# A change to a kernel

A Trainium2 kernel in raw Bass. Each change is traced through the code before it is run; then its result is given, and at the end why.

## The inputs

From the reference program:

~~~python
D_MODEL = 1024
BATCH = 1
SEQ = 128
DEPTH = 2
DEC_BATCH = 1
DEC_SEQ = 128
PAST_LEN = 128
GRID_W = 64
HEAD_DIM = 64
ROPE_THETA = 10000.0
ROPE_FREQS = HEAD_DIM // 4
Q_BLOCK = 128
RMS_EPS = 1e-6
N_EVEN = (DEPTH + 1) // 2
N_ODD = DEPTH // 2
A_Q_HEADS = 8
A_KV_HEADS = 2
A_GROUP = A_Q_HEADS // A_KV_HEADS
B_HEADS = 4
B_V_DIM = 2 * HEAD_DIM
A_Q_W = A_Q_HEADS * HEAD_DIM
A_KV_W = A_KV_HEADS * HEAD_DIM
B_QK_W = B_HEADS * 2 * HEAD_DIM
B_V_W = B_HEADS * B_V_DIM
AB_IN = A_Q_W + 2 * A_KV_W + 2 * B_QK_W + B_V_W
AB_OUT = A_Q_W + B_V_W
AB_SPLITS = (A_Q_W, A_Q_W + A_KV_W, A_Q_W + 2 * A_KV_W, A_Q_W + 2 * A_KV_W + B_QK_W,
             A_Q_W + 2 * A_KV_W + 2 * B_QK_W)
C_HEADS = 16
C_WIDTH = C_HEADS * HEAD_DIM
NA_ROWS = 8
NA_COLS = 16
N_EXPERTS = 16
N_GROUPS = 4
EXPERTS_PER_GROUP = N_EXPERTS // N_GROUPS
TOP_K = 2
D_EXPERT = 1024
kernel_name = 'hybrid_diffusion_prefix_step'
F32 = jnp.float32
~~~

The reference program's inputs, by name, type and shape:

~~~text
x_prompt: float32 [1, 128, 1024]
x_sample: float32 [1, 128, 1024]
cache_a_k: float32 [1, 1, 128, 2, 64]
cache_a_v: float32 [1, 1, 128, 2, 64]
cache_b_k: float32 [1, 1, 128, 4, 2, 64]
cache_b_v: float32 [1, 1, 128, 4, 128]
cache_c_k: float32 [1, 1, 128, 16, 64]
cache_c_v: float32 [1, 1, 128, 16, 64]
c: float32 [1, 1024]
c_ctx: float32 [1024]
w_mod: float32 [2, 1024, 6144]
b_mod: float32 [2, 6144]
norm_mix: float32 [2, 1024]
norm_ffn: float32 [2, 1024]
w_in_ab: float32 [1, 1024, 2304]
w_out_ab: float32 [1, 1024, 1024]
a_q_norm: float32 [1, 64]
a_k_norm: float32 [1, 64]
b_q_norm: float32 [1, 64]
b_k_norm: float32 [1, 64]
lam_q1: float32 [1, 64]
lam_k1: float32 [1, 64]
lam_q2: float32 [1, 64]
lam_k2: float32 [1, 64]
b_subln: float32 [1, 128]
w_in_c: float32 [1, 1024, 3072]
w_out_c: float32 [1, 1024, 1024]
c_q_norm: float32 [1, 64]
c_k_norm: float32 [1, 64]
c_rpb: float32 [1, 16, 15, 31]
w_router: float32 [1024, 16]
b_router: float32 [16]
w_gate: float32 [2, 16, 1024, 1024]
w_up: float32 [2, 16, 1024, 1024]
w_down: float32 [2, 16, 1024, 1024]
~~~

## The kernel

This version passes the check below. Parts that the changes do not touch are left out, as marked.

~~~python
import numpy as np
import concourse.bass as bass
from concourse import mybir
from contextlib import ExitStack
F32 = mybir.dt.float32
I32 = mybir.dt.int32
ALU = mybir.AluOpType
ACT = mybir.ActivationFunctionType
AX = mybir.AxisListType
D = 1024
P = 128
DC = D // P
TT = 2
LAYERS = 2
HD = 64
# ... lines 16 to 25 left out
UC = 512
SLOTS = 6
# ... lines 28 to 30 left out
MOE_UNITS = 12
GC = 4 * UC
AHEAD = 4
OUTSIDE = AHEAD + 2
# ... lines 35 to 44 left out
def constants():
# ... lines 46 to 66 left out
    for half, pos in enumerate((np.arange(P) // GRID_W, np.arange(P) % GRID_W)):
        angle = pos.astype(np.float32)[:, None] * freq.astype(np.float32)[None, :]
        for part, sign in ((0, -1.0), (1, 1.0)):
            at = half * 32 + part * 16
# ... lines 71 to 143 left out
def psum_jobs():
    names = [("vecT",), ("bT",)]
    for l in range(LAYERS):
# ... lines 147 to 177 left out
def build(nc, a):
    ctx = ExitStack()
    with ctx:
        def sb(name, shape, dt=F32):
            return ctx.enter_context(nc.sbuf_tensor(name, shape, dt))
        def sem(name):
            return ctx.enter_context(nc.semaphore(name))
        ring = [sb(f"ring{i}", [P, DC, UC]) for i in range(SLOTS)]
        flat = [r[:, :, :].rearrange("p c n -> p (c n)") for r in ring]
        rows4 = [r.rearrange("p (c n) -> p c n", c=4) for r in flat]
        rows2 = [r.rearrange("p (c n) -> p c n", c=2) for r in flat]
        x = sb("x", [P, TT, D])
# ... lines 190 to 192 left out
        gates = sb("gates", [P, LAYERS, UC])
# ... lines 194 to 200 left out
        modc = sb("modc", [P, LAYERS, 4, TT, DC])
        gain = sb("gain", [P, 6, HD])
        early = sb("early", [P, UC])
# ... lines 204 to 212 left out
        sco = sb("sco", [P, TT, NE])
        sel = sb("sel", [P, TT, NE])
        cmp = sb("cmp", [P, 128])
        cmq = sb("cmq", [P, 128])
        top = sb("top", [P, TT, NE])
        gsum = sb("gsum", [P, TT * NG])
        chosen = sb("chosen", [P, TT, NE])
        gate = sb("gate", [P, TT, NE])
        st2 = sb("st2", [P, 4])
        cnt = sb("cnt", [P, 4])
        cnt8 = sb("cnt8", [P, TT * NG])
        rounds = sb("rounds", [P, 1], I32)
        slot_of = sb("slot_of", [P, TT, NE])
        SLOT_COLS = ROUNDS_MAX * NE + 2
        slot_t = sb("slot_t", [P, TT, SLOT_COLS])
        gate_t = sb("gate_t", [P, TT, SLOT_COLS])
        bank = [ctx.enter_context(nc.psum_tensor(f"bank{i}", [P, 512], F32)) for i in range(8)]
        sums_bank = bank[0]
        def K(name):
            at, n = CONST[name]
            return const[:, at:at + n]
        lamv = early[:, 0:256].rearrange("p (i d) -> p i d", i=4)
        lamw = early[:, 256:384].rearrange("p (i d) -> p i d", i=2)
        subg = early[:, 384:512]
        qkv = [work[:, 3072 * t:3072 * (t + 1)] for t in range(TT)]
        cache = work[:, 6144:8192]
        QT = work[:, 8192:9216].rearrange("p (c q) -> p c q", c=8)
        KT = work[:, 9216:11264].rearrange("p (c k) -> p c k", c=8)
        PR = work[:, 11264:13312].rearrange("p (b h k) -> p b h k", b=2, h=4)
        PTs = work[:, 13312:15360].rearrange("p (b h q) -> p b h q", b=2, h=8)
        rot = work[:, 11264:13312]
        vecs, bvec = work[0:6, 13312:13312 + D], work[0:12, 13312 + D:13312 + 2 * D]
        bias = gbuf[:, :, :].rearrange("p c n -> p (c n)").rearrange("p (h k) -> p h k", h=16)
        def xn(kind, t):
            if kind:
                return tmp[:, :, :].rearrange("p u n -> p (u n)")
            return work[:, 11264 + D * t:11264 + D * (t + 1)]
        def oT(l, t, c, n=1):
            at = 3072 * t + P * c + (2304 - 4 * P if l == 0 and c >= 4 else 0)
            return work[:, at:at + n * P]
        ahead = [work[:, at:at + 4 * D].rearrange("p (c n) -> p c n", c=4) for at in (7168, 3072)]
        def kept_rows(e, c, j):
            if e == 0:
                at = (1024, 2048, 14080, 0)[c] + UC * j
                return spare[:, UC * j:UC * (j + 1)] if c == 3 else work[:, at:at + UC]
            return (gbuf[:, 2 + j, :], gbuf[:, j, :], tmp[:, j, :], (early, m4)[j][:, :])[c]
        y = work[:, 1024:3072].rearrange("p (t d) -> p t d", t=2)
        hT_flat = hT[:, :, :].rearrange("p c n -> p (c n)")
        hgT = hT_flat[:, 0:1024].rearrange("p (c s) -> p c s", c=8)
        hidT = hT_flat[:, 1024:2048].rearrange("p (c s) -> p c s", c=8)
        sg = work[:, 0:1024]
        hid = sg
        yd = work[:, 14080:15104]
        def htok(t):
            return work[:, 12288 - D * t:13312 - D * t]
        pick = work[:, 13312:13568].rearrange("p (t s) -> p t s", t=2)
        gpick = work[:, 13568:13824].rearrange("p (t s) -> p t s", t=2)
        GT = work[:, 13824:14080].rearrange("p (t q) -> p t q", t=2)
        filled = sem("bank_filled")
        emptied = {"act": sem("bank_emptied_act"), "dve": sem("bank_emptied_dve")}
        last_mod = [sem(f"last_first_mod_loaded{r}") for r in range(2)]
        dense_ld = [sem(f"dense_loaded{i}") for i in range(SLOTS)]
# ... lines 275 to 280 stand in the diff
        ld_x = [sem(f"ld_x{t}") for t in range(TT)]
        ld_cache = [sem(f"ld_cache{l}") for l in range(LAYERS)]
        ld_bias = sem("ld_bias")
        turns = sem("turns")
        out_kv = [sem(f"out_kv{l}") for l in range(LAYERS)]
        out_y = sem("out_y")
        cleared = sem("cleared")
        sig_ready, cond_ready, lam_dot, lam_exp, lam_ready = (
            sem(n) for n in ("sig_ready", "cond_ready", "lam_dot", "lam_exp", "lam_ready"))
        gate_spread = [sem(f"gate_spread{t}") for t in range(TT)]
        gates_out = sem("gates_out")
        gate_rows = nc.dram_tensor("gate_rows", (LAYERS, TT, D), F32, kind="Internal").ap()
        mod_used, mod_emptied, mod_ready, gates_taken = (
            sem(n) for n in ("mod_used", "mod_emptied", "mod_ready", "gates_taken"))
        half_squares = sem("half_squares")
        power_asked, power_taken = sem("power_asked"), sem("power_taken")
        ssq_ready, xn_ready, x_ready = sem("ssq_ready"), sem("xn_ready"), sem("x_ready")
        copied, squares, normed, bias_masked = sem("qkv_copied"), sem("squares"), sem("qk_normed"), sem("bias_masked")
        max_ready, shared, o_ready = (sem(n) for n in ("max_ready", "probs_shared", "o_ready"))
        logit_max, mask_ready, rounds_ready = (sem(n) for n in ("logit_max", "mask_ready", "rounds_ready"))
# ... lines 301 to 307 stand in the diff
            powers["norm", l, 0, 1], powers["norm", l, 0, 0] = ss[:, 1:2], ss[:, 0:1]
            powers["qk", l, 1], powers["qk", l, 0] = hss[:, 32:32 + n], hss[:, 0:n]
            if l == 0:
                powers["sub", 0, 1], powers["sub", 0, 0] = hss[:, 32:36], hss[:, 32:36]
            powers["norm", l, 1, 1], powers["norm", l, 1, 0] = ss[:, 1:2], ss[:, 0:1]
        jobs = [j for j in psum_jobs() if j]
        number = {name: k for k, (name, _) in enumerate(jobs)}
        engine_of = dict(jobs)
        done_at, seen = {}, {"act": 0, "dve": 0}
        for name, eng in jobs:
            seen[eng] += 1
            done_at[name] = seen[eng]
        one, other = ("modT", 0, 0), ("hT", 0, 0, 1, 1)
        done_at[one], done_at[other] = done_at[other], done_at[one]
        after_loop, k = set(), 0
        for j in psum_jobs():
            if j is None:
                after_loop.update(range(k, k + 7))
            else:
                k += 1
        units = dense_units(0) + dense_units(1)
        N0 = len(dense_units(0))
        unit_no = {u: i for i, u in enumerate(units)}
        def dense_slot(g):
            return (g if g < N0 else g - OUTSIDE) % SLOTS
        MOE_AT = [N0 % SLOTS, dense_slot(len(units))]
        projected = [("qkv", l, u, t) for l in range(LAYERS)
                     for name, _ in jobs if name[0:2] == ("qkv", l) for u, t in [name[2:]] if squared_cols(l, u)]
        def ring_turn(n, k):
            if n == 0:
                return k if k < SLOTS else None if k < SLOTS + AHEAD else k - AHEAD
            return MOE_UNITS - AHEAD + k if k < 4 else None if k < 6 else MOE_UNITS - OUTSIDE + k
        def used(n, k):
            if isinstance(n, int):
                return SLOTS + OUTSIDE + ring_turn(n, k) + 1
            return n * MOE_UNITS + (SLOTS + k + 1)
        def fill(name):
            return number[name] + 1
        def squares_of(name):
            return projected.index(name) + 1
        def read_at(g):
            if units[g][0] == "mod":
                l, group, k = units[g][1:]
                return mod_used, 12 * l + 4 * group + k + 1
            kind, l, u = units[g]
            return filled, fill({"in": ("qkv", l, u, 0), "out": ("wo", l, u, 0)}[kind])
        def emptied_by(name):
            return emptied[engine_of[name]], done_at[name]
        def bank_of(name):
            return bank[1 + number[name] % 7]
        w_in = [a["w_in_ab"][0], a["w_in_c"][0]]
        w_out = [a["w_out_ab"][0], a["w_out_c"][0]]
        def unit_cols(u):
            kind, l, i = u
            return min(UC, QKV_COLS[l] - i * UC) if kind == "in" else UC
        def unit_src(u):
            kind, l, i = u
            w = {"in": w_in[l], "out": w_out[l]}[kind]
            order = "(c p) n -> p c n" if kind == "out" else "(p c) n -> p c n"
            return w[:, i * UC:i * UC + unit_cols(u)].rearrange(order, p=P)
        def channels(v, c):
            return v.rearrange("r (p c) -> r c p", c=8)[:, c, :]
        def quarter(v, h, c):
            return v[:, UC * h:UC * (h + 1)].rearrange("r (p c) -> r c p", c=4)[:, c, :]
        block = ctx.enter_context(nc.Block())
        @block.sync
        def _(sp):
            def load(g):
                u, slot = units[g], dense_slot(g)
                if u[0] == "mod":
                    l, group, k = u[1:]
                    src = a["w_mod"][l].rearrange("(p r) n -> p r n", r=8)[:, 2 * k:2 * k + 2, GC * group:GC * (group + 1)]
                    sp.dma_start(rows2[slot][:, :, :], src).then_inc(dense_ld[slot], 16)
                else:
                    sp.dma_start(ring[slot][:, :, 0:unit_cols(u)], unit_src(u)).then_inc(dense_ld[slot], 16)
            def experts(l):
                def load(k, at, to, loaded):
                    w, half = [(a["w_gate"], 0), (a["w_gate"], 1), (a["w_up"], 0), (a["w_up"], 1),
                               (a["w_down"], 0), (a["w_down"], 1)][k // 2]
                    flat_w = w[l].rearrange("e k n -> (e k n)")[bass.ds(at, D * D)]
                    order = "(h p r) -> h p r" if k >= 8 else "(p h r) -> h p r"
                    sp.dma_start(to, flat_w.rearrange(order, h=2, p=P)[half]).then_inc(loaded, 16)
                def load_in_turn(k, at, wait):
                    slot = (MOE_AT[l] - OUTSIDE + k) % SLOTS
# ... lines 392 to 397 stand in the diff
                    sp.wait_ge(moe_used[l], OUTSIDE + o + 1)
                    load(k, (2 * n + k % 2) * D * D, flat[slot], moe_ld[l][slot])
                def units_of(n, i):
                    at = [sp.snap(i * (2 * D * D) + e * D * D) for e in range(2)]
                    for k in range(MOE_UNITS):
                        load_in_turn(k, at[k % 2], n * MOE_UNITS + (k + 1))
                def last_units(n):
                    at = [(2 * (PAIRS - 1) + e) * D * D for e in range(2)]
                    for k in range(MOE_UNITS - 2):
                        load_in_turn(k, at[k % 2], n * MOE_UNITS + (k + 1))
                    for half in range(2):
                        for e in range(2):
                            k = MOE_UNITS - 2 + e
                            slot = (MOE_AT[l] - OUTSIDE + k) % SLOTS
                            src = a["w_down"][l].rearrange("e k n -> (e k n)")[at[e]:at[e] + D * D].rearrange("(h p r) -> h p r", h=2, p=P)[1]
                            if half == 0:
                                sp.wait_ge(moe_used[l], n * MOE_UNITS + (k + 1))
                            cols = slice(2 * D * half, 2 * D * (half + 1))
                            sp.dma_start(flat[slot][:, cols], src[:, cols]).then_inc(last_ld[l][half], 16)
                def load_first(k):
                    slot = (MOE_AT[l] + k) % SLOTS
                    sp.wait_ge(*read_at((N0 if l == 0 else len(units)) - SLOTS + k))
                    load(k, (k % 2) * D * D, flat[slot], moe_ld[l][slot])
                def load_ahead(e):
                    load(SLOTS + e, e * D * D, ahead[e].rearrange("p c n -> p (c n)"), ahead_ld[l][e])
                def load_kept(e, c, j=None):
                    src = a["w_down"][l].rearrange("e k n -> (e k n)")[e * D * D:(e + 1) * D * D].rearrange("(h p r) -> h p r", h=2, p=P)[0]
                    for half in (0, 1) if j is None else (j,):
                        at = D * c + UC * half
                        sp.dma_start(kept_rows(e, c, half), src[:, at:at + UC]).then_inc(M[l][f"kept_loaded{e}"], 16)
                last_value = ("O", l) + turn(l, TURNS - 1)
                free = 2 * l
                for k in range(free):
                    load_first(k)
                sp.wait_ge(filled, fill(("S", l) + turn(l, TURNS - 1) + (1,)))
                load_ahead(0)
                load_kept(0, 3)
                sp.wait_ge(filled, fill(("wo", l, 1, 1)))
                load_ahead(1)
                sp.wait_ge(*emptied_by(("wo", l, 1, 1)))
                load_kept(1, 0)
                if l == 0:
                    sp.wait_ge(filled, fill(("oT", 0, 0)))
                load_kept(1, 3, 0)
                sp.wait_ge(filled, fill(last_value))
                sp.wait_ge(out_kv[l], 64 if l == 0 else 32)
                load_kept(0, 2)
                load_kept(0, 0)
                for k in range(free, SLOTS):
                    load_first(k)
                    if k == free + 1:
                        sp.wait_ge(filled, fill(("wo", l, 1, 0)))
                        load_kept(0, 1)
                        sp.wait_ge(*emptied_by(("wo", l, 1, 0)))
                        load_kept(1, 1)
                sp.wait_ge(filled, fill(("hT", l, 1, 0, 1)))
                load_kept(1, 2)
# ... lines 455 to 462 stand in the diff
                        load(k, (2 + k % 2) * D * D, ahead[k % 2].rearrange("p c n -> p (c n)"), ahead_ld[l][k % 2])
                    else:
                        load_early(1, k)
                with sp.Fori(2, PAIRS - 1) as i:
                    units_of(i, i)
                sp.wait_ge(rounds_ready, l + 1)
                more = sp.value_load(rounds[0:1, 0:1], min_val=0, max_val=ROUNDS_MAX - 1)
                with sp.If(more > 0):
                    with sp.Fori(0, more) as r:
                        units_of(r * PAIRS + (PAIRS - 1), PAIRS - 1)
                        with sp.Fori(0, PAIRS - 1) as i:
                            units_of(r * PAIRS + i + PAIRS, i)
                sp.nop()
                last_units(more * PAIRS + (PAIRS - 1))
                return more
            for g in range(N0):
                if g >= SLOTS:
                    sp.wait_ge(*read_at(g - SLOTS))
                if g == 3:
                    sp.dma_start(x[:, 1, :], a["x_sample"][0]).then_inc(ld_x[1], 16)
                    for r in range(2):
                        src = a["w_mod"][0].rearrange("(p r) n -> p r n", r=8)[:, 6 + r, 0:GC]
                        sp.dma_start(rows2[g][:, r, :], src).then_inc(last_mod[r], 16)
                    continue
                load(g)
                if g == 4:
                    sp.dma_start(x[:, 0, :], a["x_prompt"][0]).then_inc(ld_x[0], 16)
                if g == SLOTS + 1:
                    sp.dma_start(const[:, NFIRST:], a["tables"][:, NFIRST:]).then_inc(ld_const, 16)
            more = experts(0)
            for g in range(N0, len(units)):
                if g < N0 + SLOTS:
                    sp.wait_ge(moe_used[0], more * (PAIRS * MOE_UNITS) + (PAIRS * MOE_UNITS + g - N0 + 1))
                else:
                    sp.wait_ge(*read_at(g - SLOTS))
                load(g)
            experts(1)
            for t, name in ((1, "y_sample"), (0, "y_prompt")):
                for u in range(2):
                    cols = slice(u * UC, (u + 1) * UC)
                    sp.wait_ge(x_ready, 4 * 3 + 2 * (1 - t) + u + 1)
                    sp.dma_start(a[name][:, cols], x[:, t, cols]).then_inc(out_y, 16)
            sp.wait_ge(out_y, 64)
        @block.gpsimd
        def _(pool):
            pool.memset(cond[:, :, :], 0.0).then_inc(cleared, 1)
            pool.memset(gates[:, :, :], 0.0).then_inc(cleared, 1)
            def power(*which):
                v = powers[which]
                pool.wait_ge(power_asked, list(powers).index(which) + 1)
                pool.tensor_tensor(v, v, K("mhalf")[:, 0:v.shape[1]], ALU.pow).then_inc(power_taken, 1)
            pool.wait_ge(ld_first, 16)
            power("norm", 0, 0, 1)
            pool.wait_ge(cleared, 2)
            power("norm", 0, 0, 0)
            pool.wait_ge(filled, fill(("qkv", 0, 1, 1)))
            for i, name in enumerate(("a_q_norm", "a_k_norm", "b_q_norm", "b_k_norm", "c_q_norm", "c_k_norm")):
                pool.dma_start(gain[:, i, :], a[name][0].partition_broadcast(P)).then_inc(ld_small, 16)
            at = 0
            for name in ("cache_a_k", "cache_a_v", "cache_b_k", "cache_b_v"):
                src = a[name][0, 0]
                src = src.rearrange("k h s d -> k (h s d)") if len(src.shape) == 4 else src.rearrange("k h d -> k (h d)")
                pool.dma_start(cache[:, at:at + src.shape[1]], src).then_inc(ld_cache[0], 16)
                at += src.shape[1]
# ... lines 527 to 529 left out
            for l in range(LAYERS):
                for kind in range(2):
                    for u in range(2):
                        at, row = (2 + 3 * kind) * D + u * UC, 32 * (2 * kind + u) + 2 * kind
# ... lines 534 to 548 left out
            for l in range(LAYERS):
                if l == 1:
# ... lines 551 to 556 left out
                    for r in range(2):
                        for r2 in range(2):
                            src = bass.AP(rpb.tensor, rpb.offset + (r2 - r + 7) * 31 + 15 - 63, [[1, 64], [15 * 31, 16], [1, 64]])
                            pool.dma_start(bias[64 * r:64 * r + 64, :, 64 * r2:64 * r2 + 64], src).then_inc(ld_bias, 16)
# ... lines 561 to 580 left out
        def _(pe):
# ... lines 582 to 588 left out
            def arrived(u):
                g = unit_no[u]
                slot = dense_slot(g)
                pe.wait_ge(dense_ld[slot], 16 * len([h for h in range(g + 1) if dense_slot(h) == slot and h != 3]))
                return slot
            def transposes(name, parts):
                b = bank_free(name)
                for i, src in enumerate(parts):
                    ins = pe.transpose(b[:, i * P:(i + 1) * P], src, K("ident"))
                ins.then_inc(filled, 1)
            def mod(l, group, k):
# ... lines 600 to 603 left out
                for r in range(2):
                    if halves:
                        if r == 1:
                            norm(0, 0, 1)
                            keep_busy(3, bank[7])
                        pe.wait_ge(last_mod[r], 16)
                    for j in range(4):
                        rows, cols = slice(32 * j, 32 * j + 32), w[:, r, :]
                        if 2 * group + j // 2 in (2, 5):
                            out, cols = sums_bank[rows, :], cols[:, UC * j:UC * (j + 1)]
                        else:
                            out = sums_bank[rows, :].rearrange("m (p c) -> m p c", c=4)
                            cols = cols[:, D * (j // 2):D * (j // 2 + 1)].rearrange("p (q c) -> p q c", c=8)[:, :, 4 * (j % 2):4 * (j % 2) + 4]
                        ins = pe.matmul(out, cond[:, 2 * k + r, :], cols, start=(k, r) == (0, 0), stop=(k, r) == (3, 1),
                                        tile_position=(0, 32 * j))
# ... lines 619 to 672 left out
            def scores(l, j):
# ... lines 674 to 682 left out
                banks = [bank_free(("S", l, t, b, e)) for e in range(2)]
                for i in range(2):
                    for e in range(2):
                        h = 4 * b + 2 * i + e
                        kc = h // 2 if l == 1 else (h // 4 if h < 8 else 2 + (h - 8) // 2)
                        rows = slice(64 * e, 64 * e + 64)
                        ins = pe.matmul(banks[e][:, i * nk:(i + 1) * nk], QT[rows, h // 2, :], KT[rows, kc, 0:nk],
                                        start=True, stop=not biased, tile_position=(64 * e, 0))
                        if i == 1 and not biased:
                            ins.then_inc(filled, 1)
                    for e in range(2) if biased else ():
                        ins = pe.matmul(banks[e][:, i * nk + P:(i + 1) * nk], K("rev8"), bias[:, 4 * b + 2 * i + e, :],
# ... lines 695 to 705 left out
            def values(l, j):
# ... lines 707 to 721 left out
                elif l == 0:
                    for kc in range(1 + t):
                        for e in range(2):
                            ins = pe.matmul(ob[64 * e:64 * e + 64, 0:2 * P], keys(kc, 640 + HD * b, 128 + HD * b, HD),
                                            pt[:, 4 * kc + 2 * e:4 * kc + 2 * e + 2, :], start=kc == 0, stop=kc == t,
                                            tile_position=(0, 64 * e))
                else:
                    for i in range(2):
                        for kc in range(1 + t):
                            for e in range(2):
                                at = HD * (4 * b + 2 * i + e)
                                ins = pe.matmul(ob[64 * e:64 * e + 64, i * P:(i + 1) * P], keys(kc, 2 * C_W + at, C_W + at, HD),
                                                pt[:, 4 * kc + 2 * e + i, :], start=kc == 0, stop=kc == t,
                                                tile_position=(0, 64 * e))
# ... lines 736 to 754 left out
                pe.matmul(b[:, 16:32], K("upper"), chosen[:, 1, :], start=True, stop=False)
                pe.matmul(b[:, 16:32], K("ones"), chosen[:, 0, :], start=False, stop=True)
                pe.matmul(b[:, 32:48], K("ones"), chosen[:, 0, :], start=True, stop=False)
                pe.matmul(b[:, 32:48], K("ones"), chosen[:, 1, :], start=False, stop=True).then_inc(filled, 1)
            def meanwhile(l, point):
                job = {"in": project, "modT": mod_transposed, "wo": out_project, "rt": logits,
                       "oT": outputs_transposed, "hT": norm, "T": heads_transposed, "pos": positions}
                for item in FILL[l].get(point, []):
                    if item[0] == "mod":
                        mod(*item[1:])
                    elif item[0] == "nextT":
                        mod_transposed(1, 0)
                    else:
                        job[item[0]](l, *item[1:])
            def attention(l):
                meanwhile(l, "head")
                heads_transposed(l, 1)
                meanwhile(l, "keys")
                scores(l, 0)
                scores(l, 1)
                meanwhile(l, "scores")
                for j in range(TURNS):
                    probs_transposed(l, j)
                    if j + 2 < TURNS:
                        scores(l, j + 2)
                    meanwhile(l, (j,))
                    values(l, j)
                    meanwhile(l, j)
            def experts(l):
                m = M[l]
                def gather(n, first=False):
                    pe.wait_ge(m["picked"], n + 1)
                    for h in range(2):
                        if not first:
                            pe.wait_ge(m["gate_taken"], 2 * n + h - 1)
                        for c in range(4):
                            for t in range(TT):
                                at = (4 * h + c) * P
                                ins = pe.matmul(bank[h][:, c * P:(c + 1) * P], htok(t)[:, at:at + P], pick[:, t, :],
                                                start=t == 0, stop=t == 1)
                        ins.then_inc(m["gathered"], 1)
                def scatter(n):
                    for h in range(2):
                        pe.wait_ge(m[f"yd{h}_ready"], n)
                        for t in (1, 0):
                            pe.matmul(bank[4 + 2 * t + h][:, :], GT[:, t, :], yd[:, h * UC:(h + 1) * UC],
                                      start=True, stop=True).then_inc(m["scattered"], 1)
                def product(n, k, banks, lhs, ready, half_done=None):
                    early = isinstance(n, int)
                    turn_of = ring_turn(n, k) if early else k - OUTSIDE
                    kept = turn_of is None
                    apart = kept and (n, k) == (0, SLOTS + 2)
                    slots = [0, 0] if kept else [(MOE_AT[l] + turn_of + e) % SLOTS for e in range(2)]
                    h = k // 2 % 2
                    for e in range(2):
                        if apart:
                            pe.wait_ge(m[f"kept_loaded{e}"], 128)
                        elif kept:
                            pe.wait_ge(ahead_ld[l][e], 16 * (n + 1))
                        else:
                            pe.wait_ge(moe_ld[l][slots[e]], (0 if early else 32 * n) + 16 * (1 + turn_of // SLOTS))
                    def weights(e, c, j):
# ... lines 817 to 823 stand in the diff
                        for c in range(4):
                            for e in range(2):
                                ins = pe.matmul(bank[banks[j]][64 * e:64 * e + 64, :], lhs[:, 4 * h + c, 64 * e:64 * e + 64],
                                                weights(e, c, j),
                                                start=(h, c) == (0, 0), stop=(h, c) == (1, 3), tile_position=(0, 64 * e))
                                if (j, c) == (1, 3) and not kept:
                                    ins.then_inc(moe_used[l], 1)
                        if early and (n, k, j) == (0, SLOTS, 1):
                            ins.then_inc(m["up_done"], 1)
                        if half_done and j == 0:
                            ins.then_inc(half_done, 1)
                def last_product(n):
                    k = MOE_UNITS - 2
                    slots = [(MOE_AT[l] - OUTSIDE + k + e) % SLOTS for e in range(2)]
                    pe.wait_ge(m["ht_ready"], 2 * n + 2)
                    for half in range(2):
                        pe.wait_ge(last_ld[l][half], 32)
                        for j in range(2):
                            for c in range(2 * half, 2 * half + 2):
                                for e in range(2):
                                    ins = pe.matmul(bank[6 + j][64 * e:64 * e + 64, :], hidT[:, 4 + c, 64 * e:64 * e + 64],
                                                    rows4[slots[e]][:, c, j * UC:(j + 1) * UC],
                                                    start=False, stop=c == 3, tile_position=(0, 64 * e))
                                    if (j, c) == (1, 3):
                                        ins.then_inc(moe_used[l], 1)
                            if (half, j) == (1, 0):
                                ins.then_inc(m["down_half"], 1)
                def expert_gate_rows(t):
                    pe.wait_ge(gates_taken, 2 * l + 2)
                    for u in range(2):
                        i = 4 + 2 * u + t
                        pe.matmul(bank[4 + 2 * t + u][:, :], K("selg")[:, i:i + 1].to_broadcast([P, P]), gates[:, l, :],
                                  start=True, stop=True).then_inc(m["gates_spread"], 1)
                def last_scatter(n):
                    for t in (1, 0):
                        for h in range(2):
                            if t == 1:
                                pe.wait_ge(m[f"yd{h}_ready"], n)
                            pe.matmul(bank[4 + 2 * t + h][:, :], GT[:, t, :], yd[:, h * UC:(h + 1) * UC],
                                      start=True, stop=True).then_inc(m["scattered"], 1)
                def hidden_transposed(n, h):
                    pe.wait_ge(m["hid_done"], 2 * n + h + 1)
                    for c in range(4):
                        ins = pe.transpose(bank[4 + h][:, c * P:(c + 1) * P], quarter(hid, h, c), K("ident"))
                    ins.then_inc(m["ht_done"], 1)
                last = number["pos", l]
                before, behind = ([jobs[k][0] for k in range(last - 6, last + 1) if (bank_of(jobs[k][0]) is bank[1]) == first] for first in (True, False))
                pe.wait_ge(*emptied_by(before[0]))
                for t in range(TT):
                    for h in range(2):
                        pe.wait_ge(*emptied_by(("hk", l, t, h)))
                pe.sem_inc(moe_used[l], SLOTS + OUTSIDE)
                def pair(n, final=False):
                    product(n, 0, (0, 1), hgT, m["hg_ready"])
                    if not (isinstance(n, int) and n == 0):
                        scatter(n)
                    pe.wait_ge(m["gates_picked"], n + 1)
                    for t in range(TT):
                        ins = pe.transpose(bank[3][:, t * P:(t + 1) * P], gpick[:, t, :], K("ident"))
                    ins.then_inc(m["gt_done"], 1)
                    product(n, 2, (0, 1), hgT, m["hg_ready"], m["gate_half"])
                    pe.wait_ge(m["gt_ready"], n + 1)
# ... lines 886 to 889 left out
                    if final:
                        expert_gate_rows(0)
                        pe.wait_ge(m["gates_ready"], 4)
                    product(n, 6, (2, 3), hgT, m["hg_ready"], m["up_half"])
# ... lines 894 to 899 left out
                    product(n, 8, (6, 7), hidT, m["ht_ready"])
                    if final:
                        last_product(n)
                    else:
                        product(n, 10, (6, 7), hidT, m["ht_ready"], m["down_half"])
                pe.sem_inc(m["scattered"], 4)
                if AHEAD > 2:
# ... lines 907 to 929 left out
            for l in range(LAYERS):
                if l == 1:
                    mod(1, 1, 0)
                    pe.wait_ge(M[0]["y_added"], more * (4 * PAIRS) + (4 * PAIRS + 4))
# ... lines 934 to 944 left out
        def _(act):
            for row, src in ((0, a["c_ctx"]), (1, a["c"]), (2, a["norm_mix"]), (4, a["norm_ffn"])):
                n = 2 if row >= 2 else 1
                src = src.rearrange("(r p) -> r p", p=D) if len(src.shape) == 1 else src
                act.dma_start(vecs[row:row + n, :], src).then_inc(ld_vec, 16)
            act.dma_start(bvec, a["b_mod"].rearrange("l (r p) -> (l r) p", p=D)).then_inc(ld_vec, 16)
# ... lines 951 to 997 left out
            def heads_transposed(l, t):
                own = P * t
                for i in range(2 + K_JOBS[l, t]):
                    name = ("T", l, t, i)
                    act.wait_ge(filled, fill(name))
                    src = bank_of(name)[:, :].rearrange("p (c q) -> p c q", c=4)
# ... lines 1004 to 1008 left out
                    elif i == 2:
                        for kv in range(2):
                            for half in range(2):
                                ins = act.activation(KT[64 * half:64 * half + 64, kv, 0:own + P],
# ... lines 1013 to 1018 left out
                    act.activation(dst, src, ACT.Copy).then_inc(emptied["act"], 1)
# ... lines 1020 to 1069 left out
            def experts(l):
                m = M[l]
                def gathered(n):
                    for h in range(2):
                        act.wait_ge(m["gathered"], 2 * n + h + 1)
                        act.activation(hgT[:, 4 * h:4 * h + 4, :], bank[h][:, :].rearrange("p (c s) -> p c s", c=4),
                                       ACT.Copy).then_inc(m["hg_ready"], 1)
                def hidden_transposed(n, h):
                    act.wait_ge(m["ht_done"], 2 * n + h + 1)
                    act.activation(hidT[:, 4 * h:4 * h + 4, :], bank[4 + h][:, :].rearrange("p (c s) -> p c s", c=4),
                                   ACT.Copy).then_inc(m["ht_ready"], 1)
                def sigmoid(n, h):
                    if h == 0:
                        act.wait_ge(m["gate_half"], n + 1)
                    else:
                        act.wait_ge(moe_used[l], used(n, 3))
                    act.activation(sg[:, h * UC:(h + 1) * UC], bank[h][:, :], ACT.Sigmoid).then_inc(m["sig_done"], 1)
                def pair(n, final=False):
                    act.wait_ge(m["gt_done"], n + 1)
                    act.activation(GT[:, :, :], bank[3][:, 0:2 * P].rearrange("p (t q) -> p t q", t=2),
                                   ACT.Copy).then_inc(m["gt_ready"], 1)
                    sigmoid(n, 0)
                    sigmoid(n, 1)
                    if final:
                        for i, (t, u) in enumerate(((1, 0), (1, 1), (0, 0), (0, 1))):
                            act.wait_ge(m["gates_spread"], i + 1)
                            act.activation(gbuf[:, 2 * t + u, :], bank[4 + 2 * t + u][:, :], ACT.Copy).then_inc(m["gates_ready"], 1)
# ... lines 1097 to 1100 left out
                    act.wait_ge(moe_used[l], used(n, 11))
                    act.activation(yd[:, UC:2 * UC], bank[7][:, :], ACT.Copy).then_inc(m["yd1_ready"], 1)
# ... lines 1103 to 1112 left out
            for l in range(LAYERS):
# ... lines 1114 to 1141 left out
        def _(dve):
# ... lines 1143 to 1152 left out
            def mod(l, group):
# ... lines 1154 to 1163 left out
                for v in (2, 5):
                    if v // 2 == group:
                        dve.wait_ge(ld_gb, 128)
                        for u in range(2):
                            j = 2 * (v % 2) + u
                            rows = slice(32 * j, 32 * j + 2)
# ... lines 1170 to 1179 left out
            def norm_asked(l, kind, t):
                if (kind, t) == (1, 0):
                    dve.wait_ge(half_squares, l + 1)
                    then(dve.tensor_scalar(ss[:, 2:3], ss[:, 0:1], 1.0 / D, EPS, ALU.mult, ALU.add))
                    dve.wait_ge(ssq_ready, 4 * l + 4)
                    dve.scalar_tensor_tensor(out=ss[:, 0:1], in0=ss[:, 3:4], scalar=1.0 / D, in1=ss[:, 2:3], op0=ALU.mult, op1=ALU.add).then_inc(power_asked, 1)
                    return
                dve.wait_ge(ssq_ready, 2 * (2 * l + kind) + 2 - t)
                ask(("norm", l, kind, t), D)
# ... lines 1189 to 1234 left out
            def rotate():
# ... lines 1236 to 1247 left out
                for lo, n in ROPED:
                    cols = slice(lo, lo + n * HD)
                    ins = dve.tensor_tensor(qkv[1][:, cols], qkv[1][:, cols], rot[:, cols], ALU.add)
# ... lines 1251 to 1303 left out
            def out_project(l, u, t):
                name, k, cols = ("wo", l, u, t), 2 * t + u, slice(u * UC, (u + 1) * UC)
# ... lines 1306 to 1309 left out
                dve.tensor_tensor(x[:, t, cols], x[:, t, cols], tmp[:, k % 2, :], ALU.add).then_inc(x_ready, 1)
# ... lines 1311 to 1355 left out
            def router(l):
                flat = lambda v: v[:, :, :].rearrange("p t e -> p (t e)")
# ... lines 1358 to 1364 left out
                beaten(flat(top), flat(sel), TT * NG, EG)
                then(dve.scalar_tensor_tensor(out=flat(chosen), in0=flat(top), scalar=float(EG - 2), in1=flat(sel), op0=ALU.is_lt, op1=ALU.mult))
                dve.tensor_scalar(flat(top), flat(top), float(EG - 2), None, ALU.is_lt)
                then(dve.tensor_reduce(gsum[:, :], flat(chosen).rearrange("p (g i) -> p g i", i=EG), AX.X, ALU.add))
                beaten(cnt8[:, :], gsum[:, :], TT, NG)
                by_group = lambda v: flat(v).rearrange("p (g i) -> p g i", i=EG)
# ... lines 1371 to 1397 left out
                    ins = dve.tensor_tensor(table(slot_t, t), by_rounds(slot_of[:, t, :]), K("before").rearrange("p (r e) -> p r e", e=NE), ALU.add)
# ... lines 1399 to 1404 left out
            def experts(l):
                m = M[l]
# ... lines 1407 to 1412 left out
                def gated_one_hots(n):
# ... lines 1414 to 1418 left out
                    ins.then_inc(m["gates_picked"], 1)
# ... lines 1420 to 1424 left out
                def gated(n, h):
                    dve.wait_ge(m["sig_done"], 2 * n + h + 1)
                    half = slice(h * UC, (h + 1) * UC)
                    dve.tensor_tensor(hid[:, half], sg[:, half], bank[h][:, :], ALU.mult).then_inc(m["gate_taken"], 1)
                def hidden(n, h):
                    dve.wait_ge(m["gate_taken"], 2 * n + h + 1)
                    half = slice(h * UC, (h + 1) * UC)
                    if h == 0:
                        dve.wait_ge(m["up_half"], n + 1)
                    elif isinstance(n, int) and n == 0:
                        dve.wait_ge(m["up_done"], 1)
                    else:
                        dve.wait_ge(moe_used[l], used(n, 7))
                    dve.tensor_tensor(hid[:, half], hid[:, half], bank[2 + h][:, :], ALU.mult).then_inc(m["hid_done"], 1)
                def add_scattered(n):
                    for h in range(2):
                        for t in (1, 0):
                            dve.wait_ge(m["scattered"], 4 * n + (2 * h + 2 - t))
                            cols = slice(h * UC, (h + 1) * UC)
                            dve.tensor_tensor(y[:, t, cols], y[:, t, cols], bank[4 + 2 * t + h][:, :], ALU.add).then_inc(m["y_added"], 1)
                def add_earlier(n):
                    dve.wait_ge(m["y_added"], 4 * n + 4)
                    dve.wait_ge(m["gates_ready"], 4)
                    for u in range(2):
                        for t in range(TT):
                            cols = slice(u * UC, (u + 1) * UC)
                            then(dve.tensor_tensor(tmp[:, t, :], y[:, t, cols], gbuf[:, 2 * t + u, :], ALU.mult))
                            ins = dve.tensor_tensor(x[:, t, cols], x[:, t, cols], tmp[:, t, :], ALU.add)
                    then(ins)
                def add_last(n, u, t):
                    count, cols = 2 * (1 - t) + u + 1, slice(u * UC, (u + 1) * UC)
                    dve.wait_ge(m["scattered"], 4 * n + count)
                    dve.tensor_tensor(tmp[:, u, :], bank[4 + 2 * t + u][:, :], gbuf[:, 2 * t + u, :], ALU.mult).then_inc(m["y_added"], 1)
                    dve.wait_ge(m["y_added"], 4 * n + count)
                    dve.tensor_tensor(x[:, t, cols], x[:, t, cols], tmp[:, u, :], ALU.add).then_inc(x_ready, 1)
                def pair(n, final=False):
                    if not (isinstance(n, int) and n == 0):
                        add_scattered(n)
                    dve.wait_ge(m["gt_done"], n + 1)
# ... lines 1464 to 1471 left out
                    dve.wait_ge(m["down_half"], n + 1)
                    dve.tensor_copy(yd[:, 0:UC], bank[6][:, :]).then_inc(m["yd0_ready"], 1)
# ... lines 1474 to 1505 left out
            for l in range(LAYERS):
# ... lines 1507 to 1544 left out
_INS = ["x_prompt", "x_sample", "cache_a_k", "cache_a_v", "cache_b_k", "cache_b_v", "cache_c_k", "cache_c_v",
        "c", "c_ctx", "w_mod", "b_mod", "norm_mix", "norm_ffn", "w_in_ab", "w_out_ab", "a_q_norm", "a_k_norm",
        "b_q_norm", "b_k_norm", "lam_q1", "lam_k1", "lam_q2", "lam_k2", "b_subln", "w_in_c", "w_out_c",
        "c_q_norm", "c_k_norm", "c_rpb", "w_router", "b_router", "w_gate", "w_up", "w_down"]
# ... lines 1549 to 1552 left out
def kernel(**inputs):
# ... lines 1554 to 1563 left out
    for name, shape in _OUTS:
        flat = nc.dram_tensor("out_" + name, (P, int(np.prod(shape)) // P), F32, kind="ExternalOutput").ap()
        aps[name] = flat
# ... lines 1567 to 1569 left out
~~~

## The check

Each version is built for the chip and then run in the instruction-level simulator with its race detector on. The run must end, and the outputs must be finite and agree with the reference within bounds. A version can fail by a data race, a semaphore race, a deadlock, NaN or inf, wrong values, a read of memory that it has not written, or a refusal by the build. The simulator fills memory that was never written with NaN and refuses most reads of bytes that still belong to an earlier tile. The race detector takes semaphore waits and drains, with what follows from them, as order. Queue order serves between TensorE's matmuls and transposes, except in the row-tile case below; on another engine it does not order a compute instruction's write after an earlier compute instruction's read, whatever the distance. It also counts as data races, when nothing orders them, two engines on one PSUM bank and 32-partition quadrant, reads included; two matmuls from different row tiles of one tiling mode into one bank and quadrant; and two Pool instructions in which different Q7 cores both read or both write the same 16 partitions, the cores being counted from each operand's start partition. A wait on an engine's compute instruction covers its earlier compute instructions. Most reads of SBUF or PSUM bytes last written under another tensor's name are refused, padding included.

## Change 1, to the kernel above

~~~diff
--- before.py
+++ after.py
@@ -275,6 +275,7 @@
         moe_used = [sem(f"moe_used{l}") for l in range(LAYERS)]
         moe_ld = [[sem(f"moe_loaded{l}_{i}") for i in range(SLOTS)] for l in range(LAYERS)]
         last_ld = [[sem(f"last_loaded{l}_{h}") for h in range(2)] for l in range(LAYERS)]
+        half_ld = [sem(f"first_halves_loaded{l}") for l in range(LAYERS)]
         ahead_ld = [[sem(f"ahead_loaded{l}_{e}") for e in range(2)] for l in range(LAYERS)]
         ld_first, ld_const, ld_vec, ld_gb, ld_small, ld_router = (
             sem(n) for n in ("ld_first_const", "ld_const", "ld_vec", "ld_gate_bias", "ld_small", "ld_router"))
@@ -301,7 +302,7 @@
         dve_step = sem("dve_step")
         M = [{n: sem(f"{n}{l}") for n in (
             "up_done", "picked", "gathered", "hg_ready", "sig_done", "hid_done", "scattered", "y_added",
-            "gates_spread", "gates_ready", "kept_loaded0", "kept_loaded1", "gates_picked", "gt_done", "gt_ready", "ht_done", "ht_ready", "yd0_ready", "yd1_ready", "gate_half", "up_half", "down_half", "gate_taken")} for l in range(LAYERS)]
+            "gates_spread", "gates_ready", "kept_loaded0", "kept_loaded1", "gates_picked", "gt_done", "gt_ready", "ht_done", "ht_ready", "yd0_ready", "yd1_ready", "rows_half", "gate_half", "up_half", "down_half", "gate_taken")} for l in range(LAYERS)]
         powers = {}
         for l in range(LAYERS):
             n = SQUARED[l] // HD
@@ -392,6 +393,16 @@
                     sp.wait_ge(moe_used[l], wait)
                     sp.sem_inc(turns, 1)
                     load(k, at, flat[slot], moe_ld[l][slot])
+                def load_halves(k, half):
+                    for e in range(2):
+                        slot = (MOE_AT[l] + ring_turn(0, k + e)) % SLOTS
+                        if half == 0:
+                            sp.wait_ge(M[l]["rows_half"], 1)
+                        else:
+                            sp.wait_ge(moe_used[l], OUTSIDE + ring_turn(0, k + e) + 1)
+                        src = a["w_down"][l].rearrange("e k n -> (e k n)")[e * D * D:(e + 1) * D * D].rearrange("(h p r) -> h p r", h=2, p=P)[1]
+                        cols = slice(2 * D * half, 2 * D * (half + 1))
+                        sp.dma_start(flat[slot][:, cols], src[:, cols]).then_inc(half_ld[l] if half == 0 else moe_ld[l][slot], 16)
                 def load_early(n, k):
                     o = ring_turn(n, k)
                     slot = (MOE_AT[l] + o) % SLOTS
@@ -455,8 +466,8 @@
                 sp.wait_ge(gates_taken, 2 * l + 2)
                 sp.wait_ge(filled, fill(("modT", 1, 2 * l)))
                 load_kept(1, 3, 1)
-                for k in range(SLOTS + AHEAD, MOE_UNITS):
-                    load_early(0, k)
+                for half in range(2):
+                    load_halves(SLOTS + AHEAD, half)
                 for k in range(MOE_UNITS):
                     if ring_turn(1, k) is None:
                         sp.wait_ge(M[l]["up_done"], 1)
@@ -817,7 +828,23 @@
                         if apart:
                             return kept_rows(e, c, j)
                         return (ahead[e] if kept else rows4[slots[e]])[:, c, j * UC:(j + 1) * UC]
+                    if early and (n, k) == (0, SLOTS + AHEAD):
+                        pe.wait_ge(half_ld[l], 32)
                     pe.wait_ge(ready, 2 * n + 1 + h)
+                    if early and (n, k) == (0, 0):
+                        for half in range(2):
+                            for j in range(2):
+                                if (half, j) == (0, 1):
+                                    pe.wait_ge(ready, 2)
+                                for c in range(2 * half, 2 * half + 2):
+                                    for e in range(2):
+                                        ins = pe.matmul(bank[banks[j]][64 * e:64 * e + 64, :], lhs[:, c, 64 * e:64 * e + 64], weights(e, c, j),
+                                                        start=c == 0, stop=False, tile_position=(0, 64 * e))
+                                        if (j, c) == (1, 3):
+                                            ins.then_inc(moe_used[l], 1)
+                            if half == 0:
+                                ins.then_inc(m["rows_half"], 1)
+                        return
                     for j in range(2):
                         if (k, j) == (0, 1):
                             pe.wait_ge(ready, 2 * n + 2)
~~~

### Trace

1. The diff, hunk by hunk.
- Hunk 1: a new semaphore `half_ld[l]`, one per layer.
- Hunk 2: a new semaphore `rows_half` in `M[l]`.
- Hunk 3: `load_halves(k, half)` on SP loads `w_down` half `[1]` of experts 0 and 1 into `flat[slot]` in two column halves of 2048. It waits on `rows_half` or `moe_used[l]` and increments `half_ld[l]` or `moe_ld[l][slot]`.
- Hunk 4: `load_early(0, 10)` and `load_early(0, 11)` become `load_halves(10, 0)` and `load_halves(10, 1)`.
- Hunk 5: `product(0, 10)` waits `half_ld[l] >= 32`. `product(0, 0)` runs in the order half, j, c, e on `bank[0]` and `bank[1]`, increments `rows_half` after half 0, and returns.

2. Slots and values. `SLOTS + AHEAD` is 10 and `OUTSIDE` is 6. `ring_turn(0, 10)` is 6 and `ring_turn(0, 11)` is 7, so the slots are `(MOE_AT[l] + 6) % 6 = MOE_AT[l]` and `(MOE_AT[l] + 1) % 6`. `load_first(0)` and `load_first(1)` filled the same two slots. `product(0, 0)` reads them, with `turn_of` 0 and `slots = [MOE_AT[l], MOE_AT[l] + 1]` mod 6. The new loads therefore overwrite what `product(0, 0)` reads.

3. Does half 0 overwrite columns still being read? `flat` is 8 × 512 = 4096 columns, and `rows4` splits it into four rows of 1024. `cols = slice(0, 2048)` is c = 0, 1 and `slice(2048, 4096)` is c = 2, 3. In the new branch, half 0 runs `for c in range(0, 2)` for both j and both e: eight matmuls, reading columns 0 to 2047 of both slots. Half 1 reads only c = 2, 3. After half 0, `ins` is the matmul (j, c, e) = (1, 1, 1), and it carries `ins.then_inc(m["rows_half"], 1)`. The Trainium skill, "PSUM — Partial Sum Buffer", states that matmuls start and complete in program order, and it requires the increment to sit on the matmul itself, as it does here. `sp.wait_ge(M[l]["rows_half"], 1)` stands before each half-0 DMA. The write thus follows all eight reads, and it is disjoint from the columns that half 1 reads at the same time. The earlier `load_first` write is ordered through PE's `moe_ld` wait at 16.

4. Does half 1 wait long enough? `pe.sem_inc(moe_used[l], SLOTS + OUTSIDE)` sets 12. The matmul (j, c, e) = (1, 3, 0) makes 13 and (1, 3, 1) makes 14, the same count of two as in the general loop. The waits are `OUTSIDE + ring_turn + 1`: 13 for e = 0 and 14 for e = 1. (1, 3, 0) is the last read of the e = 0 slot and (1, 3, 1) the last of the e = 1 slot. These are the values `load_early` used, `OUTSIDE + o + 1` with o = 6, 7, so the downstream `used(0, 3) = 12 + 3 + 1 = 16` is still reached by `product(0, 2)`.

5. Semaphore counts of the DMAs. `half_ld[l]` receives two increments of 16 and PE waits for 32. The Trainium skill, "DMA: Bandwidth & Descriptors", warns that two DMAs in flight on one semaphore can meet a partial wait early. Here 32 is the full total, so only both completions meet it. Each `moe_ld[l][slot]` still receives one increment of 16 for this turn. `product(0, 10)` waits `16 * (1 + 6 // 6) = 32`, made of `load_first` and half 1. Could the next load on that slot fill the count? It is ring turn 12 or 13: `ring_turn(1, 6) = 12`, with wait 6 + 12 + 1 = 19. Pair 0 counts: k = 0 gives 14, k = 2 gives 16, k = 4 gives 18, k = 6 and 8 are kept and add nothing, and k = 10 gives 19 and 20. So that load follows PE's own wait and its reads. Later counts, `32 * n + ...`, are unchanged because the number of increments is unchanged.

6. Does the data match? The old `load(10, 0, ...)` took `k // 2 = 5`, `(w_down, 1)`, with order `"(h p r) -> h p r"`, at offsets 0 and `D * D`. The new source is `[e * D * D:(e + 1) * D * D]`, the same order, index `[1]`, shape [128, 4096]. Each DMA moves [128, 2048] fp32 with a contiguous last dimension from SP, with no cast. Both halves are written under the name `ring{i}` before `product(0, 10)` reads them, guarded by the waits at 32 and 32.

7. PSUM flags in the new order. k = 0 gives h = 0, so `lhs[:, c, ...]` equals the old `lhs[:, 4 * h + c, ...]`, `start=c == 0` equals `(h, c) == (0, 0)`, and `stop` was False for h = 0. Four groups are open: banks 0 and 1, partitions 0–63 and 64–127. Can one start clear another group's bits? According to the Trainium skill, "PSUM — Partial Sum Buffer", a starting matmul clears its own bank over the quadrants it writes. The sequence is bank 0 c = 0 (start, each e on its own quadrants), c = 1, then bank 1 c = 0, 1, then bank 0 c = 2, 3 and bank 1 c = 2, 3. Each bank and quadrant pair gets one start, and it comes first. All matmuls share row tile 0, `tile_position=(0, 64 * e)`. The sums keep the order c = 0 to 3.

8. Waits dropped by the early `return`. The general loop holds `if (k, j) == (0, 1): pe.wait_ge(ready, 2 * n + 2)`, which keeps bank 1 from being written while ACT copies it in `gathered`. The branch keeps it: `if (half, j) == (0, 1): pe.wait_ge(ready, 2)` comes before the first bank 1 write. Bank 0 is guarded by `pe.wait_ge(ready, 2 * n + 1 + h)`, which is 1 and also covers `hgT[:, 0:4, :]`. `up_done` belongs to k = 6, and `half_done` is None for k = 0. `isinstance(n, int)` and n = 0 restrict the branch to one call per layer, so `rows_half` reaches exactly 1.

9. Can SP and PE wait on each other? `product(0, 0)` needs `load_first(0)` and `load_first(1)`, which SP issues before `load_halves`. Its other waits are unchanged. SP formerly blocked at this point on `moe_used >= 13`, a later event of the same product, so `rows_half` adds no new cycle. PE's `half_ld` wait at k = 10 needs only `rows_half`, which PE raised earlier. The removed `load_early(0, k)` calls carried only the `moe_used` waits retained in step 4; the `turns` increment belongs to `load_in_turn`.

10. Build limits. Four semaphores are added. The printed ones number about 113 before: two `M` sets of 23, 12 `moe_ld`, 6 `dense_ld`, 8 in `last_ld` and `ahead_ld`, and about 40 others. That stays under the 256 on the core, of which some are reserved. The matmul at (1, 1, 1) carries one increment, and those at (1, 3, e) carry one each. No SBUF or PSUM space is added.

11. Weighing. No step reached a fault. The riskiest new access is the half-0 DMA into columns 0 to 2047 of a ring slot while PE still reads columns 2048 to 4095. `sp.wait_ge(M[l]["rows_half"], 1)` closes it, together with the disjoint column ranges. The version is expected to pass.

Verdict before the run: it passes the check (chance of passing: 90 in 100).

### Result

The version passed the check. It also gave the right result on a Trainium2 chip.

## Why change 1 passed

A near version failed with a data race:

~~~text
PsumBankConflict: PSUM bank conflict (core 0): Activation READ(bank1) and the earlier PE WRITE(bank1) both use PSUM bank 1, partitions 0-31, and nothing orders them: the earlier instruction is PE instruction #503 and engine Activation is only synchronized with PE instructions through #500.
Prior Instruction I-1790 :  PE Matmult out=[dt.float32@bank1_set:[[512, 64], [1, 512]]] in=[dt.float32@ring5_set+512:[[4096, 128], [1, 512]], dt.float32@hT_set:[[2048, 128], [1, 64]]] start_tensor_calc=True stop_tensor_calc=False tile_size=(128, 64) tile_position=(0, 0) 
[cut]
~~~

From that version to this one:

~~~diff
--- before.py
+++ after.py
@@ -833,14 +833,15 @@
                     pe.wait_ge(ready, 2 * n + 1 + h)
                     if early and (n, k) == (0, 0):
-                        for c in range(4):
+                        for half in range(2):
                             for j in range(2):
-                                for e in range(2):
-                                    ins = pe.matmul(bank[banks[j]][64 * e:64 * e + 64, :], lhs[:, c, 64 * e:64 * e + 64], weights(e, c, j),
-                                                    start=c == 0, stop=False, tile_position=(0, 64 * e))
-                                    if (j, c) == (1, 3):
-                                        ins.then_inc(moe_used[l], 1)
-                            if c == 0:
-                                pe.wait_ge(ready, 2)
-                            if c == 1:
+                                if (half, j) == (0, 1):
+                                    pe.wait_ge(ready, 2)
+                                for c in range(2 * half, 2 * half + 2):
+                                    for e in range(2):
+                                        ins = pe.matmul(bank[banks[j]][64 * e:64 * e + 64, :], lhs[:, c, 64 * e:64 * e + 64], weights(e, c, j),
+                                                        start=c == 0, stop=False, tile_position=(0, 64 * e))
+                                        if (j, c) == (1, 3):
+                                            ins.then_inc(moe_used[l], 1)
+                            if half == 0:
                                 ins.then_inc(m["rows_half"], 1)
                         return
~~~

The change holds at the first write to PSUM bank 1 in the new branch of `product(0, 0)`. ScalarE's `gathered` copies `bank[0]`, then `bank[1]`, and raises `hg_ready` to 1, then 2. The line `if (half, j) == (0, 1): pe.wait_ge(ready, 2)` stands before any j = 1 matmul, so TensorE enters bank 1 only after that copy. The old loop did this with `if (k, j) == (0, 1)`.

The near version placed `if c == 0: pe.wait_ge(ready, 2)` after its j loop, so both (c, j) = (0, 1) matmuls ran behind `ready >= 1` only. The message shows the first as I-1790: `bank1`, `ring5_set+512` (j = 1, c = 0), `start_tensor_calc=True`, `tile_position=(0, 0)`. The message names the reader as `Activation READ(bank1)` and cuts its instruction line. In the printed `experts` code that read is the h = 1 copy in `gathered`, since ScalarE's other read of `bank[1]`, `sigmoid(0, 1)`, waits for `moe_used[l]` at 16, which is raised by a later matmul.

The rule is in the message and in the check: two engines must not use one bank and quadrant unordered. On a chip the write could also overwrite gathered values before they are copied (not run).

The other risk, the half-0 DMA into columns 0 to 2047, is closed by `sp.wait_ge(M[l]["rows_half"], 1)`, raised on the last matmul that reads them.

The trace in hindsight. Step 8 decided it: it found the bank 1 wait kept before the first j = 1 matmul, the line the near version misplaced. Step 11 ranked the half-0 DMA as riskiest instead; steps 3 to 5 closed that one. One count, in step 10, is false.

Step 5 rested on left-out lines for the k = 4 call in its pair-0 count. Step 7 took `weights` and the old flags from printed lines. Step 9's "other waits are unchanged" holds by the diff, and its no-cycle claim spans left-out PE lines. Step 10's "about 40 others" is too low: the printed lines declare 52 others, so 124 semaphores before the change, not about 113, and 128 after it, still under the 256 on the core, of which some are reserved. The pass settles the build and deadlock doubts, and the chip run gave the right result.

To carry over. When a matmul loop over several PSUM banks is copied out and its nesting reordered, find the first write to each bank in the new order and check that the wait for that bank's last reader on another engine stands before it.
